# Start of each matmul phase reordered: hi/lo product order in the first unit, position of the norm statistics, and matching reordering on ScalarE and VectorE

A Trainium2 kernel in raw Bass, reviewed for correctness before it was run.

## The reference

~~~python
import jax, jax.numpy as jnp
from jax import lax
import numpy as np
D_MODEL = 1024
BATCH = 1
SEQ = 512
DEPTH = 2
N_META = 16
BLOCK = 128
HEAD_DIM = 64
RWKV_WIDTH = D_MODEL // 2
FOX_WIDTH = D_MODEL - RWKV_WIDTH
RWKV_HEADS = RWKV_WIDTH // HEAD_DIM
FOX_HEADS = FOX_WIDTH // HEAD_DIM
D_FF = 2816
LORA_DECAY = 64
LORA_A = 64
LORA_V = 32
LORA_G = 160
NORM_EPS = 1e-6
LNX_EPS = 64e-5
NEG_INF = -1e30
N_RWKV_COLS = 3 * RWKV_WIDTH + LORA_DECAY + LORA_A + LORA_G
N_FOX_COLS = 3 * FOX_WIDTH + FOX_HEADS
N_COLS = N_RWKV_COLS + N_FOX_COLS
kernel_name = 'hybrid_rwkv7_fox_macaron_trunk'
def _split(t, sizes):
    return jnp.split(t, np.cumsum(sizes)[:-1].tolist(), axis=-1)
def rms_norm(x, g):
    xf = x.astype(jnp.float32)
    y = xf * lax.rsqrt(jnp.mean(xf * xf, axis=-1, keepdims=True) + NORM_EPS)
    return (y * g.astype(jnp.float32)).astype(x.dtype)
def swiglu(x, w_in, w_out):
    gate, up = jnp.split(x @ w_in, 2, axis=-1)
    return (jax.nn.silu(gate) * up) @ w_out
def token_shift(y, mu):
    prev = jnp.pad(y, ((0, 0), (1, 0), (0, 0)))[:, :-1]
    return y + (prev - y) * mu
def rwkv7_scan(r, decay, k, v, kk, a):
    def step(S, inp):
        r_t, w_t, k_t, v_t, kk_t, a_t = inp
        sa = jnp.einsum('bhvk,bhk->bhv', S, -kk_t)
        S = S * w_t[:, :, None, :] + sa[..., None] * (kk_t * a_t)[:, :, None, :] + v_t[..., None] * k_t[:, :, None, :]
        return S, jnp.einsum('bhvk,bhk->bhv', S, r_t)
    b, _, h, n = r.shape
    s0 = jnp.zeros((b, h, n, n), jnp.float32)
    xs = tuple(jnp.moveaxis(t, 1, 0) for t in (r, decay, k, v, kk, a))
    _, out = lax.scan(step, s0, xs)
    return jnp.moveaxis(out, 0, 1)
def fox_attention(q, k, v, log_f):
    b, L, h, dh = q.shape
    n_blocks = -(-L // BLOCK)
    lp = n_blocks * BLOCK
    pad = lp - L
    c = jnp.cumsum(log_f, axis=1)
    def lpad(t):
        return jnp.pad(t, ((0, 0), (pad, 0)) + ((0, 0),) * (t.ndim - 2))
    qp, kp, vp, cp = lpad(q), lpad(k), lpad(v), lpad(c)
    k_bhkd = kp.transpose(0, 2, 1, 3)
    v_bhkd = vp.transpose(0, 2, 1, 3)
    c_key = cp.transpose(0, 2, 1)
    q_blocks = jnp.moveaxis(qp.reshape(b, n_blocks, BLOCK, h, dh), 1, 0)
    c_blocks = jnp.moveaxis(cp.reshape(b, n_blocks, BLOCK, h), 1, 0)
    key_pos = jnp.arange(lp)
    key_valid = key_pos >= pad
    scale = dh ** -0.5
    def one_block(args):
        i, qb, cb = args
        s = jnp.einsum('bqhd,bhkd->bhqk', qb, k_bhkd).astype(jnp.float32) * scale
        s = s + cb.transpose(0, 2, 1)[..., None] - c_key[:, :, None, :]
        q_pos = i * BLOCK + jnp.arange(BLOCK)
        mask = (key_pos[None, :] <= q_pos[:, None]) & key_valid[None, :]
        p = jax.nn.softmax(jnp.where(mask, s, NEG_INF), axis=-1)
        return jnp.einsum('bhqk,bhkd->bqhd', p.astype(v_bhkd.dtype), v_bhkd)
    out = lax.map(one_block, (jnp.arange(n_blocks), q_blocks, c_blocks))
    return jnp.moveaxis(out, 0, 1).reshape(b, lp, h, dh)[:, pad:]
def token_mixer(u, w_proj, mu, vres, v_first, decay_up, decay_bias, iclr_up, iclr_bias, gate_up,
                k_k, k_a, r_k, ln_x_w, ln_x_b, forget_bias, fox_out_gain, w_out):
    b, L, _ = u.shape
    y = u @ w_proj
    r, k, v, wd, ad, gd = _split(token_shift(y[..., :N_RWKV_COLS], mu),
                                 [RWKV_WIDTH] * 3 + [LORA_DECAY, LORA_A, LORA_G])
    qf, kf, vf, fl = _split(y[..., N_RWKV_COLS:N_COLS], [FOX_WIDTH] * 3 + [FOX_HEADS])
    w_log = -jax.nn.softplus(-(decay_bias + jnp.tanh(wd) @ decay_up)) - 0.5
    decay = jnp.exp(-jnp.exp(w_log.astype(jnp.float32)))
    a = jax.nn.sigmoid(iclr_bias + ad @ iclr_up)
    g = jax.nn.sigmoid(gd) @ gate_up
    if vres is None:
        v_first = v
    else:
        mu_v, v_up, v_bias = vres
        vd = token_shift(y[..., N_COLS:], mu_v)
        v = v + (v_first - v) * jax.nn.sigmoid(v_bias + vd @ v_up)
    def heads(t):
        return t.reshape(b, L, RWKV_HEADS, HEAD_DIM).astype(jnp.float32)
    kk = heads(k * k_k)
    kk = kk / jnp.maximum(jnp.linalg.norm(kk, axis=-1, keepdims=True), 1e-12)
    k = k * (1 + (a - 1) * k_a)
    rh, kh, vh = heads(r), heads(k), heads(v)
    o = rwkv7_scan(rh, heads(decay), kh, vh, kk, heads(a))
    o = (o - o.mean(-1, keepdims=True)) * lax.rsqrt(jnp.var(o, axis=-1, keepdims=True) + LNX_EPS)
    o = o.reshape(b, L, RWKV_WIDTH) * ln_x_w + ln_x_b
    bonus = (jnp.sum(rh * kh * r_k, axis=-1, keepdims=True) * vh).reshape(b, L, RWKV_WIDTH)
    o_rwkv = ((o + bonus) * g).astype(u.dtype)
    def fh(t):
        return t.reshape(b, L, FOX_HEADS, HEAD_DIM)
    log_f = jax.nn.log_sigmoid((fl + forget_bias).astype(jnp.float32))
    of = fox_attention(fh(qf), fh(kf), fh(vf), log_f).astype(jnp.float32)
    of = of * lax.rsqrt(jnp.mean(of * of, axis=-1, keepdims=True) + NORM_EPS)
    o_fox = (of.reshape(b, L, FOX_WIDTH) * fox_out_gain).astype(u.dtype)
    return jnp.concatenate([o_rwkv, o_fox], axis=-1) @ w_out, v_first
def setup_inputs(seed: int = 0) -> dict:
    key = jax.random.key(seed)
    ks = jax.random.split(key, 24)
    f32 = jnp.float32
    def nrm(k, shape, scale):
        return jax.random.normal(k, shape, f32) * scale
    def unif(k, shape, lo, hi):
        return jax.random.uniform(k, shape, f32, lo, hi)
    dm1 = DEPTH - 1
    return {
        'x': nrm(ks[0], (BATCH, SEQ, D_MODEL), 1.0),
        'meta_tokens': nrm(ks[1], (N_META, D_MODEL), 1.0),
        'norm_gains': 1.0 + nrm(ks[2], (DEPTH, 6, D_MODEL), 0.02),
        'ffn_w_in': nrm(ks[3], (DEPTH, 2, D_MODEL, 2 * D_FF), D_MODEL ** -0.5),
        'ffn_w_out': nrm(ks[4], (DEPTH, 2, D_FF, D_MODEL), D_FF ** -0.5),
        'w_in': nrm(ks[5], (DEPTH, D_MODEL, N_COLS), D_MODEL ** -0.5),
        'w_in_vres': nrm(ks[6], (dm1, D_MODEL, LORA_V), D_MODEL ** -0.5),
        'shift_mu': unif(ks[7], (DEPTH, N_RWKV_COLS), 0.0, 1.0),
        'shift_mu_vres': unif(ks[8], (dm1, LORA_V), 0.0, 1.0),
        'decay_up': nrm(ks[9], (DEPTH, LORA_DECAY, RWKV_WIDTH), 0.1),
        'decay_bias': unif(ks[10], (DEPTH, RWKV_WIDTH), -6.0, -1.0),
        'iclr_up': nrm(ks[11], (DEPTH, LORA_A, RWKV_WIDTH), 0.5 * LORA_A ** -0.5),
        'iclr_bias': nrm(ks[12], (DEPTH, RWKV_WIDTH), 0.1),
        'gate_up': nrm(ks[13], (DEPTH, LORA_G, RWKV_WIDTH), LORA_G ** -0.5),
        'vres_up': nrm(ks[14], (dm1, LORA_V, RWKV_WIDTH), 0.5 * LORA_V ** -0.5),
        'vres_bias': 1.0 + nrm(ks[15], (dm1, RWKV_WIDTH), 0.1),
        'k_k': 0.85 + nrm(ks[16], (DEPTH, RWKV_WIDTH), 0.02),
        'k_a': 1.0 + nrm(ks[17], (DEPTH, RWKV_WIDTH), 0.02),
        'r_k': nrm(ks[18], (DEPTH, RWKV_HEADS, HEAD_DIM), 0.1),
        'ln_x_w': 1.0 + nrm(ks[19], (DEPTH, RWKV_WIDTH), 0.02),
        'ln_x_b': nrm(ks[20], (DEPTH, RWKV_WIDTH), 0.02),
        'forget_bias': unif(ks[21], (DEPTH, FOX_HEADS), 1.0, 6.0),
        'fox_out_gain': 1.0 + nrm(ks[22], (DEPTH, FOX_WIDTH), 0.02),
        'w_out': nrm(ks[23], (DEPTH, D_MODEL, D_MODEL), D_MODEL ** -0.5),
    }
def reference(x, meta_tokens, norm_gains, ffn_w_in, ffn_w_out, w_in, w_in_vres, shift_mu, shift_mu_vres,
              decay_up, decay_bias, iclr_up, iclr_bias, gate_up, vres_up, vres_bias, k_k, k_a, r_k,
              ln_x_w, ln_x_b, forget_bias, fox_out_gain, w_out):
    b = x.shape[0]
    meta = jnp.broadcast_to(meta_tokens[None].astype(x.dtype), (b, N_META, D_MODEL))
    h = jnp.concatenate([meta, x], axis=1)
    v_first = None
    for i in range(DEPTH):
        g = norm_gains[i]
        h = h + 0.5 * rms_norm(swiglu(rms_norm(h, g[0]), ffn_w_in[i, 0], ffn_w_out[i, 0]), g[1])
        if i == 0:
            w_proj, vres = w_in[0], None
        else:
            w_proj = jnp.concatenate([w_in[i], w_in_vres[i - 1]], axis=1)
            vres = (shift_mu_vres[i - 1], vres_up[i - 1], vres_bias[i - 1])
        m, v_first = token_mixer(rms_norm(h, g[2]), w_proj, shift_mu[i], vres, v_first,
                                 decay_up[i], decay_bias[i], iclr_up[i], iclr_bias[i], gate_up[i],
                                 k_k[i], k_a[i], r_k[i], ln_x_w[i], ln_x_b[i], forget_bias[i],
                                 fox_out_gain[i], w_out[i])
        h = h + rms_norm(m, g[3])
        h = h + 0.5 * rms_norm(swiglu(rms_norm(h, g[4]), ffn_w_in[i, 1], ffn_w_out[i, 1]), g[5])
    return h[:, N_META:]
_drawn_inputs = setup_inputs
def setup_inputs(seed=0):
    import zlib
    import numpy as np
    out = dict(_drawn_inputs(seed))
    spreads = {}
    factors = {'shift_mu_vres': 29.776,
     'iclr_bias': 3.054,
     'vres_bias': 142.48,
     'k_k': 29.22,
     'k_a': 5.579,
     'ln_x_w': 27.061,
     'ln_x_b': 59.755,
     'fox_out_gain': 12.986,
     'w_in_vres': 8.0,
     'vres_up': 8.0}
    for name, (base, spread) in spreads.items():
        noise = np.random.default_rng([zlib.crc32(name.encode()), seed]).standard_normal(out[name].shape)
        drawn = base * np.exp(spread * noise) if base else spread * noise
        out[name] = __import__('jax').numpy.asarray(drawn.astype(out[name].dtype))
    for name, factor in factors.items():
        out[name] = (out[name] * factor).astype(out[name].dtype)
    return out
~~~

## The kernel before

This version passed the check below.

Parts that the change does not touch are left out, as marked.

~~~python
from contextlib import ExitStack
import numpy as np
import concourse.bass as bass
from concourse import mybir
D_MODEL = 1024
SEQ = 512
N_META = 16
DEPTH = 2
D_FF = 2816
HEAD = 64
WIDTH = 512
P = 128
T = SEQ + N_META
HT = T // 2
DT = D_MODEL // P
WT = WIDTH // P
FT = D_FF // P
FH = FT // 2
CHUNK = 64
N_CHUNK = -(-T // CHUNK)
LAST = T - (N_CHUNK - 1) * CHUNK
QT = [0, 107, 214, 321, 428, 528]
NQ = len(QT) - 1
HEADS = WIDTH // HEAD
NORM_EPS = 1e-6
LNX_EPS = 64e-5
DECAY = float(np.exp(-0.5))
NEG = -1e30
POOL_TILES = (0, 2, 4)
UNIT = 16 * P
OUT_UNIT = FH * P
FFN_UNITS = 2 * (FH + DT)
PROJ_UNITS = 14
WO_UNITS = DT // 2
LAYER_UNITS = 2 * FFN_UNITS + PROJ_UNITS + WO_UNITS
QF, KF, VF, R, K, V, WA, GD, MISC = 0, 4, 8, 12, 16, 20, 24, 25, 26
N_TILES = 27
FORGET_ROW = 64
GAIN, MU = 0, 6 * DT
DBIAS = MU + N_TILES - R
IBIAS, VBIAS, KKG, KAG, RKG, LNW, LNB, FOXG = (DBIAS + WT * n for n in range(1, 9))
FBIAS = FOXG + WT
N_PAR = FBIAS + 1
LEVELS = 6
IDENT, ONES, HEADSUM, CAUSAL, PAIRMASK = 0, 128, 256, 384, 512
LEVEL = PAIRMASK + 256
RESET = LEVEL + LEVELS * P
N_CONST = RESET + T
F32 = mybir.dt.float32
F32R = mybir.dt.float32r
ALU = mybir.AluOpType
ACT = mybir.ActivationFunctionType
AX = mybir.AxisListType
def build(nc, h_in, ffn_in, ffn_out, proj, w_out, lora, params, consts, out):
    ctx = ExitStack()
    with ctx:
        def sb(name, shape, dt=F32):
            return ctx.enter_context(nc.sbuf_tensor(name, shape, dt))
        def sem(name):
            return ctx.enter_context(nc.semaphore(name))
# ... lines 61 to 72 left out
        with ExitStack() as low:
            def lo_sb(name, shape, dt=F32):
                return low.enter_context(nc.sbuf_tensor(name, shape, dt))
# ... lines 76 to 92 left out
        with ExitStack() as f:
            def ff_sb(name, shape, dt=F32):
                return f.enter_context(nc.sbuf_tensor(name, shape, dt))
# ... lines 96 to 107 left out
        ps = ctx.enter_context(nc.psum_tensor("ps", [P, 8, 512], F32))
# ... lines 109 to 136 left out
        ident4 = spread(ident, WT)
        def pair(b):
            return ps[:, b:b + 2, 0:HT]
        def halves(ap):
            return ap.rearrange("p (a t) -> p a t", a=2)
        raw_loaded = [sem("raw_loaded0"), sem("raw_loaded1")]
# ... lines 143 to 253 left out
        def unit_base(l, phase):
            return l * LAYER_UNITS + {"a": 0, "proj": FFN_UNITS, "wo": FFN_UNITS + PROJ_UNITS,
                                      "b": FFN_UNITS + PROJ_UNITS + WO_UNITS}[phase]
        def slot(base, k):
            return (base + k) % 2
        def units(eng, n, body, first=0):
            turns = max(n - 3, 0) // 2
            body(first, 0)
# ... lines 262 to 272 left out
        PIECES = (2, 1, 1, 1, 1, 1, 1, 1, 1, 1, 1, 1, 1, 2, 2)
# ... lines 274 to 281 left out
        def norm_bank(l, n):
            if n % 2 == 0:
                return 4 * (1 - unit_base(l, ("a", "proj", "b")[n // 2]) % 2)
            end = (unit_base(l, "a") + FFN_UNITS, unit_base(l, "wo") + WO_UNITS, unit_base(l, "b") + FFN_UNITS)[n // 2]
            return 4 * (end % 2)
        def post_count(l, n):
            return DT * (3 * l + {0: 0, 1: 1, 3: 2}[n])
        block = ctx.enter_context(nc.Block())
        @block.sync
        def _(sp):
            def load(source, cols, base, k, i=0):
                u = i * 2 + k
                wait(sp, w_split, u + (base - 1))
                sp.dma_start(raw[:, slot(base, k), 0:cols], source(u)).then_inc(raw_loaded[slot(base, k)], 16)
            def ffn(l, which, f):
                for fh in range(2):
                    base = unit_base(l, which) + fh * (FH + DT)
                    units(sp, FH, lambda k, i: load(lambda u: ffn_in[f, u + fh * FH], UNIT, base, k, i))
                    units(sp, DT, lambda k, i: load(lambda u: ffn_out[f, fh, u], OUT_UNIT, base + FH, k, i))
            sp.dma_start(prm[:, :], params).then_inc(small_loaded, 16)
            for l in range(DEPTH):
                ffn(l, "a", 2 * l)
                units(sp, PROJ_UNITS, lambda k, i: load(lambda u: proj[l, u], UNIT, unit_base(l, "proj"), k, i))
                sp.wait_ge(evacuated, unit_base(l, "wo"))
                sp.dma_start(lora_w, lora[l, :, 0:3 * WIDTH]).then_inc(lora_loaded, 16)
                sp.wait_ge(att_read, WT * NQ * (l + 1))
                sp.dma_start(gate_w, lora[l, :, 3 * WIDTH:5 * WIDTH]).then_inc(gate_loaded, 16)
                units(sp, WO_UNITS, lambda k, i: load(lambda u: w_out[l, u], UNIT, unit_base(l, "wo"), k, i))
                ffn(l, "b", 2 * l + 1)
            sp.wait_ge(h_ready, DT * 3 * DEPTH)
            sp.dma_start(out, h[:, :, N_META:T]).then_inc(stored, 16)
            sp.wait_ge(stored, 16)
        @block.tensor
        def _(pe):
            def product(out_ap, w, x, first=True, last=True):
                return pe.matmul(out_ap, w, x, start=first, stop=last)
            def gemm(q, n_m, n_k, xh, xl, before=None):
                for m in range(n_m):
                    for k in range(n_k):
                        if before is not None and m == 0:
                            before(k)
                        cols = slice((m * n_k + k) * P, (m * n_k + k + 1) * P)
                        for n, (w, x) in enumerate(((w_hi, xh), (w_hi, xl), (w_lo, xh))):
                            for half in range(2):
                                ins = product(ps[:, 4 * q + 2 * m + half, 0:HT], w[:, q, cols],
                                              x[:, k, half * HT:(half + 1) * HT],
                                              k == 0 and n == 0, k == n_k - 1 and n == 2)
                    yield ins
            def start_unit(u, base):
                pe.wait_ge(w_split, u + (base + 1))
                wait(pe, evacuated, u + (base - 1))
            def both(bank, w, x, first=True, last=True):
                for half in range(2):
                    ins = product(ps[:, bank + half, 0:HT], w, x[:, half * HT:(half + 1) * HT], first, last)
                return ins
            def statistics(l, n, units_before):
                s = 6 * l + n
                pe.wait_ge(sq_ready, DT * (s + 1))
                pe.wait_ge(acc_added, (DT - 1) * (s + 1))
                wait(pe, evacuated, units_before)
                both(norm_bank(l, n), ones, acc).then_inc(stat_done, 1)
            def operand(g):
                return lambda k: pe.wait_ge(x_lo_ready, DT * g + k + 1)
            def ffn(l, which, f, g, n):
                for fh in range(2):
                    base = unit_base(l, which) + fh * (FH + DT)
                    def unit_in(k, i):
                        u = i * 2 + k
                        first = fh == 0 and k == 0
                        if fh == 0 and k == 1:
                            pe.wait_ge(root_ready, 6 * l + n + 1)
                        start_unit(u, base)
                        gate, up = gemm(slot(base, k), 2, DT, x_hi, x_lo, operand(g) if first else None), None
                        next(gate).then_inc(gate_done, 1)
                        next(gate).then_inc(unit_done, 1)
                        if first:
                            statistics(l, n, base)
                    def unit_out(k, i):
                        start_unit(i * 2 + k, base + FH)
                        before = (lambda kt: pe.wait_ge(hid_lo_ready, FH * (2 * f + fh) + kt + 1)) if k == 0 else None
                        next(gemm(slot(base + FH, k), 1, FH, hid_hi, hid_lo, before)).then_inc(unit_done, 1)
                    units(pe, FH, unit_in)
                    units(pe, DT, unit_out)
                statistics(l, n + 1, unit_base(l, which) + FFN_UNITS)
                pe.wait_ge(root_ready, 6 * l + n + 2)
            def projection(l):
                base = unit_base(l, "proj")
                def unit(k, i):
                    if k == 1:
                        pe.wait_ge(root_ready, 6 * l + 3)
                    start_unit(i * 2 + k, base)
                    for ins in gemm(slot(base, k), 1 if k == PROJ_UNITS - 1 else 2, DT, x_hi, x_lo, operand(4 * l + 1) if k == 0 else None):
                        pass
                    ins.then_inc(unit_done, 1)
                    if k == 0:
                        statistics(l, 2, base)
                units(pe, PROJ_UNITS, unit)
            def forget_gates(l):
                pe.wait_ge(evacuated, unit_base(l, "wo"))
                pe.wait_ge(c_ready, l + 1)
                for j in range(NQ):
                    n = QT[j + 1] - QT[j]
                    ins = pe.transpose(ps[0:n, 4 + j // 4, (j % 4) * P:(j % 4 + 1) * P], c_all[:, QT[j]:QT[j + 1]], ident)
                ins.then_inc(c_turned, 1)
                pe.wait_ge(c_tok_ready, l + 1)
            def attend(l, pr, n_piece):
                pairs = pr + l * WT
                step = pairs * (2 * NQ)
                def scores(s):
                    j, a = divmod(s, 2)
                    nk = QT[j + 1]
                    wide = nk > 512
                    if s < 2:
                        pe.wait_ge(q_ready, pairs * 2 + (a + 1))
                        pe.wait_ge(c_key_ready, pairs * 2 + 2)
                    else:
                        pe.wait_ge(score_read, step + (s if wide else s - 1))
                    for half, (c0, c1) in enumerate([(0, HT), (HT, T)] if wide else [(0, nk)]):
                        ins = product(ps[0:nk - QT[j], 4 + (half if wide else a), 0:c1 - c0], qz[:, a, QT[j]:nk],
                                      tiles[:, bass.ds((pr + KF) * T + c0, c1 - c0)])
                    ins.then_inc(scored, 1)
                def turn(s):
# ... lines 404 to 410 left out
                    for i in range(j + 1):
                        ni = QT[i + 1] - QT[i]
                        ins = product(ps[0:ni, 6, i * n:(i + 1) * n], prob[0:n, a, QT[i]:QT[i + 1]], diag[0:n, a, 0:n])
                    ins.then_inc(prob_turned, 1)
                def values(s):
                    j, a = divmod(s, 2)
                    n = QT[j + 1] - QT[j]
                    pe.wait_ge(prob_t_ready, step + (s + 1))
                    if a == 0 and j:
                        pe.wait_ge(att_read, pairs * NQ + j)
                    for i in range(j + 1):
                        ni = QT[i + 1] - QT[i]
                        ins = product(ps[:, 7, 0:n], vz[0:ni, a, i, :], prob_t[0:ni, a, i, 0:n],
                                      a == 0 and i == 0, a == 1 and i == j)
                    if a == 1:
# ... lines 426 to 448 left out
            def low_rank(l):
                pe.wait_ge(lora_loaded, 16 * (l + 1))
                pe.wait_ge(lora_in, 3 * (l + 1))
                for m in range(WT):
                    n = WT * l + m
                    todo = [(WA, decay_done, decay_sig, n), (WA, iclr_done, iclr_sig, n), (MISC, vres_done, vres_sig, n - WT)]
                    for i, (src, done, read, count) in enumerate(todo[:3 if l else 2]):
                        if m:
                            pe.wait_ge(read, count)
                        both(2 * i, lora_w[:, i * WIDTH + m * P:i * WIDTH + (m + 1) * P], tile(src)).then_inc(done, 1)
                    pe.wait_ge(ksq_ready, n + 1)
# ... lines 460 to 469 left out
            def chunks(l):
# ... lines 471 to 547 left out
                pair_loop(pe, pair_of_chunks)
                chunk(N_CHUNK - 1, 0, LAST, lambda place: None)
            def head_outputs(l):
                pe.wait_ge(state_ready, N_CHUNK * (l + 1))
# ... lines 552 to 562 left out
                def variance(m):
                    pe.wait_ge(osq_ready, WT * l + m + 1)
                    if m >= 2:
                        pe.wait_ge(oln_ready, WT * l + m - 1)
                    both(2 * (m % 2), headsum, aa[:, m, :]).then_inc(var_done, 1)
                def gate(m):
                    if m >= 2:
                        pe.wait_ge(o_ready, WT * l + m - 1)
                    b = 4 + 2 * (m % 2)
                    both(b, gate_w[:, m * P:(m + 1) * P], tile(GD), True, False)
                    both(b, gate_w[:, WIDTH + m * P:WIDTH + (m + 1) * P], tile(MISC), False, True).then_inc(g_done, 1)
                for m in (0, 1):
                    mean(m)
                for m in (0, 1):
                    fox_sum(m)
                for m in (2, 3):
                    mean(m)
                for m in (2, 3):
                    fox_sum(m)
                pe.wait_ge(oc_ready, WT * (l + 1))
                variance(0)
                variance(1)
                pe.wait_ge(fln_ready, WT * (l + 1))
                gate(0)
                gate(1)
                variance(2)
                variance(3)
                gate(2)
                gate(3)
            def mixer_out(l):
                base = unit_base(l, "wo")
                def unit(k, i):
                    start_unit(i * 2 + k, base)
                    if k == 0:
                        pe.wait_ge(o_ready, WT * (l + 1))
                    before = (lambda kt: pe.wait_ge(x_lo_ready, DT * (4 * l + 2) + 2 * (kt % WT) + 1 + (kt < WT))) if k == 0 else None
                    for ins in gemm(slot(base, k), 2, DT, x_hi, x_lo, before):
                        pass
                    ins.then_inc(unit_done, 1)
                units(pe, WO_UNITS, unit)
                statistics(l, 3, base + WO_UNITS)
                pe.wait_ge(root_ready, 6 * l + 4)
            pe.wait_ge(cst_loaded, 16)
            for l in range(DEPTH):
                ffn(l, "a", 2 * l, 4 * l, 0)
                projection(l)
                forget_gates(l)
                low_rank(l)
                chunks(l)
                head_outputs(l)
                mixer_out(l)
                ffn(l, "b", 2 * l + 1, 4 * l + 3, 4)
        @block.scalar
        def _(act):
            eps_pre, eps_half, eps_lnx, one = (eps[:, n:n + 1] for n in range(4))
            def copy(dst, src):
                return act.activation(dst, src, ACT.Copy)
            def split_hi(cols, base, k, i=0):
                u = i * 2 + k
                act.wait_ge(raw_loaded[slot(base, k)], i * 16 + 16 * ((base + k) // 2 + 1))
                wait(act, unit_done, u + (base - 1))
                copy(w_hi[:, slot(base, k), 0:cols], raw[:, slot(base, k), 0:cols]).then_inc(hi_ready, 1)
            def square(s, k, i, ap):
                if k == 0:
                    wait(act, stat_done, s)
                    act.activation(acc[:, :], ap, ACT.Square).then_inc(sq_ready, 1)
                else:
                    wait(act, acc_added, i * 2 + ((DT - 1) * s + max(k - 2, 0)))
                    act.activation(sqb[:, k % 2, :], ap, ACT.Square).then_inc(sq_ready, 1)
            def inverse_root(l, n, scale, bias):
                count = 6 * l + n + 1
                act.wait_ge(stat_done, count)
                act.activation(halves(root[:, :]), pair(norm_bank(l, n)), ACT.Ln, bias=bias, scale=scale).then_inc(root_ready, 1)
                act.wait_ge(root_ready, count)
                act.activation((rs_pre, rs_post)[n % 2][:, :], root[:, :], ACT.Exp, scale=-0.5).then_inc(rs_ready, 1)
            def prepare(l, g, n, units_before):
                wait(act, unit_done, units_before)
                for m in range(DT):
                    if post_count(l, g):
                        act.wait_ge(h_ready, post_count(l, g) - DT + m + 1)
                    else:
                        act.wait_ge(h_loaded[m], 16)
                    act.activation(x_hi[:, m, :], h[:, m, :], ACT.Copy, scale=par(l, GAIN + n * DT + m)).then_inc(x_hi_ready, 1)
                    square(6 * l + n, m, 0, h[:, m, :])
            def ffn(l, which, f, n):
                inverse_root(l, n, 1.0 / D_MODEL, eps_pre)
                for fh in range(2):
                    base = unit_base(l, which) + fh * (FH + DT)
                    def unit_in(k, i):
                        u, q = i * 2 + k, slot(base, k)
                        act.wait_ge(gs_ready, u + (FH * (2 * f + fh) + 1))
                        act.activation(sg[:, q, :], gs[:, q, :], ACT.Silu).then_inc(sg_ready, 1)
                        if k == FH - 1:
                            split_hi(OUT_UNIT, base, FH)
                        else:
                            split_hi(UNIT, base, k + 1, i)
                        act.wait_ge(hid_ready, u + (FH * (2 * f + fh) + 1))
                        copy(hid_hi[:, u, :], hid[:, q, :]).then_inc(hid_hi_ready, 1)
                    def unit_out(k, i):
                        u = i * 2 + k
                        if k < DT - 1:
                            split_hi(OUT_UNIT, base + FH, k + 1, i)
                        elif not (l == DEPTH - 1 and which == "b" and fh == 1):
                            split_hi(UNIT, base, FH + DT)
                        if fh == 1:
                            act.wait_ge(evacuated, u + (base + FH + 1))
                            square(6 * l + n + 1, k, i, y_ffn[:, u, :])
                    units(act, FH, unit_in)
                    units(act, DT, unit_out)
                inverse_root(l, n + 1, 4.0 / D_MODEL, eps_half)
            def projection(l):
                base = unit_base(l, "proj")
                inverse_root(l, 2, 1.0 / D_MODEL, eps_pre)
                def unit(k, i):
                    if k < PROJ_UNITS - 1:
                        split_hi(UNIT // 2 if k == PROJ_UNITS - 2 else UNIT, base, k + 1, i)
                units(act, PROJ_UNITS, unit)
            def forget_gates(l):
                row = slice(FORGET_ROW, FORGET_ROW + HEADS)
                act.wait_ge(fg_abs, l + 1)
                act.activation(fg[row, 1, :], fg[row, 1, :], ACT.Exp).then_inc(act_step, 1)
                act.wait_ge(act_step, l + 1)
                act.activation(fg[row, 1, :], fg[row, 1, :], ACT.Ln, bias=one[row, :]).then_inc(fg_exp, 1)
                act.wait_ge(c_turned, l + 1)
                for j in range(NQ):
                    n = QT[j + 1] - QT[j]
                    c0 = (j % 4) * P + FORGET_ROW
                    ins = copy(c_tok[0:n, j, :], ps[0:n, 4 + j // 4, c0:c0 + HEADS])
                ins.then_inc(c_tok_ready, 1)
            def attend(l, pr, n_piece):
                pairs = pr + l * WT
                step = pairs * (2 * NQ)
                def exponent(s):
                    j, a = divmod(s, 2)
                    n = QT[j + 1] - QT[j]
# ... lines 698 to 713 left out
                if n_piece == 0:
                    for a in range(2):
                        rows = slice(a * HEAD, (a + 1) * HEAD)
                        act.activation(qz[rows, a, :], tiles[rows, bass.ds((pr + QF) * T, T)], ACT.Copy, scale=HEAD ** -0.5).then_inc(q_ready, 1)
                    copy(v_pair[:, :], tiles[:, bass.ds((pr + VF) * T, T)]).then_inc(v_copied, 1)
                elif n_piece in (1, 3):
                    act.wait_ge(c_spread, pairs * 2 + (n_piece // 2 + 1))
                    copy(halves(c_key[:, n_piece // 2, :]), pair(4)).then_inc(c_key_ready, 1)
                elif n_piece == 2:
                    act.wait_ge(v_turned, pairs + 1)
# ... lines 724 to 736 left out
            def low_rank(l):
# ... lines 738 to 742 left out
                for m in range(WT):
# ... lines 744 to 747 left out
                    act.wait_ge(decay_done, n + 1)
                    act.activation(halves(ll[:, m, :]), pair(0), ACT.Sigmoid, bias=par(l, DBIAS + m)).then_inc(decay_sig, 1)
                    act.wait_ge(iclr_done, n + 1)
                    act.activation(halves(aa[:, m, :]), pair(2), ACT.Sigmoid, bias=par(l, IBIAS + m)).then_inc(iclr_sig, 1)
                    act.wait_ge(kmax_ready, n + 1)
                    act.activation(root[:, :], tmp[1], ACT.Sqrt).then_inc(kroot_ready, 1)
                    if l:
                        act.wait_ge(vres_done, n - WT + 1)
                        if m:
                            act.wait_ge(v_mixed, n - WT)
                        act.activation(halves(tmp[0]), pair(4), ACT.Sigmoid, bias=par(l, VBIAS + m)).then_inc(vres_sig, 1)
            def chunks(l):
                act.wait_ge(bonus_ready, WT * (l + 1))
# ... lines 761 to 807 left out
            def head_outputs(l):
                g, n = 4 * l + 2, WT * l
                def inv_root(dst, bank, bias, read):
                    act.activation(halves(dst), pair(bank), ACT.Ln, bias=bias, scale=1.0 / HEAD).then_inc(read, 1)
                act.wait_ge(mean_done, n + 1)
                for m in range(WT):
# ... lines 814 to 822 left out
                for m in range(WT):
                    act.wait_ge(var_done, n + m + 1)
                    inv_root(aa[:, m, :], 2 * (m % 2), eps_lnx, oln_ready)
                    act.wait_ge(oln_ready, n + m + 1)
                    act.activation(aa[:, m, :], aa[:, m, :], ACT.Exp, scale=-0.5).then_inc(ors_ready, 1)
                    if m:
                        operands(m - 1, g, n)
                operands(WT - 1, g, n)
            def operands(m, g, n):
                act.wait_ge(f_ready, n + m + 1)
                copy(x_hi[:, m + WT, :], tile(QF + m)).then_inc(x_hi_ready, 1)
                act.wait_ge(o_ready, n + m + 1)
                copy(x_hi[:, m, :], tile(R + m)).then_inc(x_hi_ready, 1)
            def mixer_out(l):
                base = unit_base(l, "wo")
# ... lines 838 to 869 left out
        def _(dve):
            links = [0]
            def link(ins):
                links[0] += 1
                ins.then_inc(dve_step, 1)
                dve.wait_ge(dve_step, links[0])
            def split_lo(cols, base, k, i=0):
                q = slot(base, k)
                dve.wait_ge(hi_ready, i * 2 + (base + k + 1))
                dve.tensor_tensor(w_lo[:, q, 0:cols], raw[:, q, 0:cols], w_hi[:, q, 0:cols], ALU.subtract).then_inc(w_split, 1)
            def x_lo_of(l, g, n, m):
                dve.wait_ge(x_hi_ready, DT * (4 * l + g) + m + 1)
                dve.scalar_tensor_tensor(x_lo[:, m, :], h[:, m, :], par(l, GAIN + n * DT + m), x_hi[:, m, :],
                                         ALU.mult, ALU.subtract).then_inc(x_lo_ready, 1)
            def update(l, post, y, following):
                by_pool, own = len(POOL_TILES) * (3 * l + post), (DT - len(POOL_TILES)) * (3 * l + post)
                dve.wait_ge(rs_ready, 6 * l + 2 * post + 2)
                def scale(m):
                    dve.tensor_tensor(y[:, m, :], y[:, m, :], rs_post[:, :], ALU.mult).then_inc(y_scaled_dve, 1)
                todo = [m for m in range(DT) if m not in POOL_TILES]
                scale(todo[0])
                for m in range(DT):
                    if m + 1 < len(todo):
                        scale(todo[m + 1])
                    if m in POOL_TILES:
                        by_pool += 1
                        dve.wait_ge(y_scaled, by_pool)
                    else:
                        own += 1
                        dve.wait_ge(y_scaled_dve, own)
                    dve.scalar_tensor_tensor(h[:, m, :], y[:, m, :], par(l, GAIN + (2 * post + 1) * DT + m), h[:, m, :],
                                             ALU.mult, ALU.add).then_inc(h_ready, 1)
                    if m and following:
                        x_lo_of(*following, m - 1)
                if following:
                    x_lo_of(*following, DT - 1)
            def ffn(l, which, f, n):
                dve.wait_ge(rs_ready, 6 * l + n + 1)
                for fh in range(2):
                    base = unit_base(l, which) + fh * (FH + DT)
                    def unit_in(k, i):
                        u, q = i * 2 + k, slot(base, k)
                        e = u + (FH * (2 * f + fh) + 1)
                        dve.wait_ge(gate_done, e)
                        dve.tensor_tensor(halves(gs[:, q, :]), pair(4 * q), halves(rs_pre[:, :]), ALU.mult).then_inc(gs_ready, 1)
                        if k == FH - 1:
                            split_lo(OUT_UNIT, base, FH)
                        else:
                            split_lo(UNIT, base, k + 1, i)
                        dve.wait_ge(unit_done, u + (base + 1))
                        dve.tensor_tensor(halves(us[:, q, :]), pair(4 * q + 2), halves(rs_pre[:, :]), ALU.mult).then_inc(evacuated, 1)
                        dve.wait_ge(hid_hi_ready, e)
                        dve.tensor_tensor(hid_lo[:, u, :], hid[:, q, :], hid_hi[:, u, :], ALU.subtract).then_inc(hid_lo_ready, 1)
                    def unit_out(k, i):
                        u, q = i * 2 + k, slot(base + FH, k)
                        if k < DT - 1:
                            split_lo(OUT_UNIT, base + FH, k + 1, i)
                        elif not (l == DEPTH - 1 and which == "b" and fh == 1):
                            split_lo(UNIT, base, FH + DT)
                        dve.wait_ge(unit_done, u + (base + FH + 1))
                        if fh == 0:
                            dve.tensor_copy(halves(y_ffn[:, u, :]), pair(4 * q)).then_inc(evacuated, 1)
                        else:
                            dve.tensor_tensor(halves(y_ffn[:, u, :]), pair(4 * q), halves(y_ffn[:, u, :]), ALU.add).then_inc(evacuated, 1)
                    units(dve, FH, unit_in)
                    units(dve, DT, unit_out)
            def projection(l):
                base = unit_base(l, "proj")
                dve.wait_ge(rs_ready, 6 * l + 3)
                def next_split(k, i):
                    if k < PROJ_UNITS - 1:
                        split_lo(UNIT // 2 if k == PROJ_UNITS - 2 else UNIT, base, k + 1, i)
                def heads_unit(k, i):
                    next_split(k, i)
                    dve.wait_ge(unit_done, i * 2 + (base + k + 1))
                    for j in range(2):
                        dst = tiles[:, bass.ds((i * 4 + (2 * k + j)) * T, T)] if not isinstance(i, int) else tile(2 * k + j)
                        ins = dve.tensor_tensor(halves(dst), pair(4 * slot(base, k) + 2 * j), halves(rs_pre[:, :]), ALU.mult)
                    ins.then_inc(evacuated, 1)
                def shifted_unit(k, i):
                    single = k == PROJ_UNITS - 1
                    next_split(k, i)
                    u = i * 2 + k
                    dve.wait_ge(unit_done, u + (base + 1))
                    wait(dve, tiles_ready, i * 4 + (15 * l + 2 * k - R))
                    for j in range(1 if single else 2):
                        ins = dve.tensor_tensor(halves(shifted[j][:, 1:T + 1]), pair(4 * slot(base, k) + 2 * j), halves(rs_pre[:, :]), ALU.mult)
                    ins.then_inc(evacuated, 1)
                    for j in range(1 if single else 2):
                        number = 2 * k + j - R
                        dve.wait_ge(delta_ready, i * 4 + (15 * l + number + 1))
                        if isinstance(i, int):
                            dst, mu = tile(R + number), par(l, MU + number)
                        else:
# ... lines 964 to 968 left out
                units(dve, R // 2, heads_unit)
                units(dve, PROJ_UNITS - R // 2, shifted_unit, R // 2)
            def forget_gates(l):
                row = slice(FORGET_ROW, FORGET_ROW + HEADS)
                link(dve.memset(c_all[:, :], 0.0))
                dve.wait_ge(tiles_ready, 15 * (l + 1))
                link(dve.tensor_scalar(fg[row, 0, :], tile(MISC)[row, :], par(l, FBIAS, FORGET_ROW, FORGET_ROW + HEADS), None, ALU.add))
                dve.scalar_tensor_tensor(fg[row, 1, :], fg[row, 0, :], -1.0, fg[row, 0, :], ALU.mult, ALU.min).then_inc(fg_abs, 1)
                dve.wait_ge(fg_exp, l + 1)
# ... lines 978 to 980 left out
            def attend(l, pr, n_piece):
# ... lines 982 to 1000 left out
                def scale(s):
# ... lines 1002 to 1006 left out
                    if s >= 2:
                        dve.wait_ge(prob_turned, step + (s - 1))
                    dve.tensor_scalar(diag[0:n, a, 0:n], cst[0:n, IDENT:IDENT + n], inv_sum[0:n, a:a + 1], None, ALU.mult).then_inc(diag_ready, 1)
                if n_piece == 0:
                    for a in range(2):
# ... lines 1012 to 1026 left out
            def low_rank(l):
                for m in range(WT):
# ... lines 1029 to 1032 left out
                    dve.wait_ge(knorm_done, n + 1)
                    dve.tensor_scalar(halves(tmp[1]), pair(6), 1e-24, None, ALU.max).then_inc(kmax_ready, 1)
                    dve.wait_ge(kroot_ready, n + 1)
                    link(dve.reciprocal(tmp[2], root[:, :]))
# ... lines 1037 to 1051 left out
                for m in range(WT):
                    n = WT * l + m
                    dve.wait_ge(bonus_done, n + 1)
                    dve.tensor_tensor(halves(bonus[:, m, :]), pair(2 * (m % 2)), halves(tile(V + m)), ALU.mult).then_inc(bonus_ready, 1)
                dve.wait_ge(bonus_ready, WT * (l + 1))
            def chunks(l):
# ... lines 1058 to 1110 left out
            def head_outputs(l):
                g, n = 4 * l + 2, WT * l
                def lows(m):
                    for i, (src, k) in enumerate(((tile(QF + m), m + WT), (tile(R + m), m))):
                        dve.wait_ge(x_hi_ready, DT * g + 2 * m + i + 1)
                        dve.tensor_tensor(x_lo[:, k, :], src, x_hi[:, k, :], ALU.subtract).then_inc(x_lo_ready, 1)
                for m in range(WT):
                    dve.wait_ge(mean_done, n + m + 1)
                    dve.scalar_tensor_tensor(halves(tile(R + m)), pair(2 * (m % 2)), -1.0 / HEAD, halves(tile(R + m)), ALU.mult, ALU.add).then_inc(oc_ready, 1)
                for m in range(WT):
                    o, of = tile(R + m), tile(QF + m)
# ... lines 1122 to 1127 left out
                    dve.wait_ge(g_done, n + m + 1)
                    dve.tensor_tensor(halves(o), halves(o), pair(4 + 2 * (m % 2)), ALU.mult).then_inc(o_ready, 1)
                    if m:
                        lows(m - 1)
                lows(WT - 1)
            def mixer_out(l):
                base = unit_base(l, "wo")
                for k in range(WO_UNITS):
                    q = slot(base, k)
                    split_lo(UNIT, base, k + 1)
                    dve.wait_ge(unit_done, base + k + 1)
                    for j in range(2):
                        ins = dve.tensor_copy(halves(y_mix[:, 2 * k + j, :]), pair(4 * q + 2 * j))
# ... lines 1141 to 1165 left out
        def _(pool):
            def add_squares(s, k, i=0):
# ... lines 1168 to 1170 left out
                pool.wait_ge(sq_ready, i * 2 + (DT * s + k + 1))
                wait(pool, acc_added, count - 1)
                pool.tensor_tensor(acc[:, :], acc[:, :], sqb[:, k % 2, :], ALU.add).then_inc(acc_added, 1)
            def ffn(l, which, f, n):
                for m in range(DT):
                    add_squares(6 * l + n, m)
                for fh in range(2):
                    base = unit_base(l, which) + fh * (FH + DT)
                    def unit_in(k, i):
                        u, q = i * 2 + k, slot(base, k)
                        pool.wait_ge(sg_ready, u + (FH * (2 * f + fh) + 1))
                        pool.wait_ge(evacuated, u + (base + 1))
                        pool.tensor_tensor(hid[:, q, :], sg[:, q, :], us[:, q, :], ALU.mult).then_inc(hid_ready, 1)
                    units(pool, FH, unit_in)
                    if fh == 1:
                        units(pool, DT, lambda k, i: add_squares(6 * l + n + 1, k, i))
            def scale_y(l, post, y):
                pool.wait_ge(rs_ready, 6 * l + 2 * post + 2)
                for m in POOL_TILES:
                    pool.tensor_tensor(y[:, m, :], y[:, m, :], rs_post[:, :], ALU.mult).then_inc(y_scaled, 1)
# ... lines 1191 to 1245 left out
_OUT = (P, DT, SEQ)
# ... lines 1247 to 1304 left out
def kernel(**inputs):
# ... lines 1306 to 1309 left out
    args = [nc.dram_tensor(f"in_{k}", a.shape, F32, kind="ExternalInput").ap() for k, a in arrays.items()]
    out = nc.dram_tensor("out_h", _OUT, F32, kind="ExternalOutput").ap()
# ... lines 1312 to 1316 left out
~~~

## The change

The change lets TensorE start each FFN, projection and mixer-output phase earlier. The first unit runs every product that needs only `x_hi`, then the `x_lo` products, so it no longer waits for the low halves at its start. The norm statistics move from after unit 0 to the middle of unit 1, so the squares and their sums have longer to finish behind matmuls. ScalarE and VectorE now split unit 1's weights before they wait for the inverse root, and the mixer output starts as soon as banks 0-3 are free.

~~~diff
--- before.py
+++ after.py
@@ -326,8 +326,25 @@
                                 ins = product(ps[:, 4 * q + 2 * m + half, 0:HT], w[:, q, cols],
                                               x[:, k, half * HT:(half + 1) * HT],
                                               k == 0 and n == 0, k == n_k - 1 and n == 2)
                     yield ins
+            def first_gemm(q, xh, xl, hi_ready_for, lo_ready_for, order=tuple(range(DT))):
+                def two(m, k, w, x, start, stop):
+                    cols = slice((m * DT + k) * P, (m * DT + k + 1) * P)
+                    for half in range(2):
+                        ins = product(ps[:, 4 * q + 2 * m + half, 0:HT], w[:, q, cols], x[:, k, half * HT:(half + 1) * HT], start, stop)
+                    return ins
+                for k in order:
+                    hi_ready_for(k)
+                    for m in range(2):
+                        two(m, k, w_hi, xh, k == order[0], False)
+                        two(m, k, w_lo, xh, False, False)
+                for m in range(2):
+                    for k in order:
+                        if m == 0:
+                            lo_ready_for(k)
+                        ins = two(m, k, w_hi, xl, False, k == order[-1])
+                    yield ins
             def start_unit(u, base):
                 pe.wait_ge(w_split, u + (base + 1))
                 wait(pe, evacuated, u + (base - 1))
             def both(bank, w, x, first=True, last=True):
@@ -340,23 +357,24 @@
                 pe.wait_ge(acc_added, (DT - 1) * (s + 1))
                 wait(pe, evacuated, units_before)
                 both(norm_bank(l, n), ones, acc).then_inc(stat_done, 1)
             def operand(g):
-                return lambda k: pe.wait_ge(x_lo_ready, DT * g + k + 1)
+                return lambda k: pe.wait_ge(x_hi_ready, DT * g + k + 1), lambda k: pe.wait_ge(x_lo_ready, DT * g + k + 1)
             def ffn(l, which, f, g, n):
                 for fh in range(2):
                     base = unit_base(l, which) + fh * (FH + DT)
                     def unit_in(k, i):
                         u = i * 2 + k
-                        first = fh == 0 and k == 0
+                        start_unit(u, base)
+                        if fh == 0 and k == 0:
+                            products = first_gemm(slot(base, k), x_hi, x_lo, *operand(g))
+                        else:
+                            products = gemm(slot(base, k), 2, DT, x_hi, x_lo)
+                        next(products).then_inc(gate_done, 1)
                         if fh == 0 and k == 1:
+                            statistics(l, n, base)
                             pe.wait_ge(root_ready, 6 * l + n + 1)
-                        start_unit(u, base)
-                        gate, up = gemm(slot(base, k), 2, DT, x_hi, x_lo, operand(g) if first else None), None
-                        next(gate).then_inc(gate_done, 1)
-                        next(gate).then_inc(unit_done, 1)
-                        if first:
-                            statistics(l, n, base)
+                        next(products).then_inc(unit_done, 1)
                     def unit_out(k, i):
                         start_unit(i * 2 + k, base + FH)
                         before = (lambda kt: pe.wait_ge(hid_lo_ready, FH * (2 * f + fh) + kt + 1)) if k == 0 else None
                         next(gemm(slot(base + FH, k), 1, FH, hid_hi, hid_lo, before)).then_inc(unit_done, 1)
@@ -366,16 +384,18 @@
                 pe.wait_ge(root_ready, 6 * l + n + 2)
             def projection(l):
                 base = unit_base(l, "proj")
                 def unit(k, i):
-                    if k == 1:
-                        pe.wait_ge(root_ready, 6 * l + 3)
                     start_unit(i * 2 + k, base)
-                    for ins in gemm(slot(base, k), 1 if k == PROJ_UNITS - 1 else 2, DT, x_hi, x_lo, operand(4 * l + 1) if k == 0 else None):
-                        pass
+                    if k == 0:
+                        products = first_gemm(slot(base, k), x_hi, x_lo, *operand(4 * l + 1))
+                    else:
+                        products = gemm(slot(base, k), 1 if k == PROJ_UNITS - 1 else 2, DT, x_hi, x_lo)
+                    for m, ins in enumerate(products):
+                        if k == 1 and m == 0:
+                            statistics(l, 2, base)
+                            pe.wait_ge(root_ready, 6 * l + 3)
                     ins.then_inc(unit_done, 1)
-                    if k == 0:
-                        statistics(l, 2, base)
                 units(pe, PROJ_UNITS, unit)
             def forget_gates(l):
                 pe.wait_ge(evacuated, unit_base(l, "wo"))
                 pe.wait_ge(c_ready, l + 1)
@@ -590,14 +610,23 @@
                 gate(2)
                 gate(3)
             def mixer_out(l):
                 base = unit_base(l, "wo")
+                order = [m + first for m in range(WT) for first in (WT, 0)]
                 def unit(k, i):
                     start_unit(i * 2 + k, base)
                     if k == 0:
-                        pe.wait_ge(o_ready, WT * (l + 1))
-                    before = (lambda kt: pe.wait_ge(x_lo_ready, DT * (4 * l + 2) + 2 * (kt % WT) + 1 + (kt < WT))) if k == 0 else None
-                    for ins in gemm(slot(base, k), 2, DT, x_hi, x_lo, before):
+                        pe.wait_ge(oln_ready, WT * (l + 1))
+                        if slot(base, 0) == 1:
+                            pe.wait_ge(o_ready, WT * (l + 1))
+                        count = {kt: DT * (4 * l + 2) + n + 1 for n, kt in enumerate(order)}
+                        products = first_gemm(slot(base, k), x_hi, x_lo, lambda kt: pe.wait_ge(x_hi_ready, count[kt]),
+                                              lambda kt: pe.wait_ge(x_lo_ready, count[kt]), order)
+                    else:
+                        if k == 1:
+                            pe.wait_ge(o_ready, WT * (l + 1))
+                        products = gemm(slot(base, k), 2, DT, x_hi, x_lo)
+                    for ins in products:
                         pass
                     ins.then_inc(unit_done, 1)
                 units(pe, WO_UNITS, unit)
                 statistics(l, 3, base + WO_UNITS)
@@ -644,19 +673,20 @@
                         act.wait_ge(h_loaded[m], 16)
                     act.activation(x_hi[:, m, :], h[:, m, :], ACT.Copy, scale=par(l, GAIN + n * DT + m)).then_inc(x_hi_ready, 1)
                     square(6 * l + n, m, 0, h[:, m, :])
             def ffn(l, which, f, n):
-                inverse_root(l, n, 1.0 / D_MODEL, eps_pre)
                 for fh in range(2):
                     base = unit_base(l, which) + fh * (FH + DT)
                     def unit_in(k, i):
                         u, q = i * 2 + k, slot(base, k)
-                        act.wait_ge(gs_ready, u + (FH * (2 * f + fh) + 1))
-                        act.activation(sg[:, q, :], gs[:, q, :], ACT.Silu).then_inc(sg_ready, 1)
                         if k == FH - 1:
                             split_hi(OUT_UNIT, base, FH)
                         else:
                             split_hi(UNIT, base, k + 1, i)
+                        if fh == 0 and k == 0:
+                            inverse_root(l, n, 1.0 / D_MODEL, eps_pre)
+                        act.wait_ge(gs_ready, u + (FH * (2 * f + fh) + 1))
+                        act.activation(sg[:, q, :], gs[:, q, :], ACT.Silu).then_inc(sg_ready, 1)
                         act.wait_ge(hid_ready, u + (FH * (2 * f + fh) + 1))
                         copy(hid_hi[:, u, :], hid[:, q, :]).then_inc(hid_hi_ready, 1)
                     def unit_out(k, i):
                         u = i * 2 + k
@@ -671,12 +701,13 @@
                     units(act, DT, unit_out)
                 inverse_root(l, n + 1, 4.0 / D_MODEL, eps_half)
             def projection(l):
                 base = unit_base(l, "proj")
-                inverse_root(l, 2, 1.0 / D_MODEL, eps_pre)
                 def unit(k, i):
                     if k < PROJ_UNITS - 1:
                         split_hi(UNIT // 2 if k == PROJ_UNITS - 2 else UNIT, base, k + 1, i)
+                    if k == 0:
+                        inverse_root(l, 2, 1.0 / D_MODEL, eps_pre)
                 units(act, PROJ_UNITS, unit)
             def forget_gates(l):
                 row = slice(FORGET_ROW, FORGET_ROW + HEADS)
                 act.wait_ge(fg_abs, l + 1)
@@ -903,20 +934,21 @@
                         x_lo_of(*following, m - 1)
                 if following:
                     x_lo_of(*following, DT - 1)
             def ffn(l, which, f, n):
-                dve.wait_ge(rs_ready, 6 * l + n + 1)
                 for fh in range(2):
                     base = unit_base(l, which) + fh * (FH + DT)
                     def unit_in(k, i):
                         u, q = i * 2 + k, slot(base, k)
                         e = u + (FH * (2 * f + fh) + 1)
-                        dve.wait_ge(gate_done, e)
-                        dve.tensor_tensor(halves(gs[:, q, :]), pair(4 * q), halves(rs_pre[:, :]), ALU.mult).then_inc(gs_ready, 1)
                         if k == FH - 1:
                             split_lo(OUT_UNIT, base, FH)
                         else:
                             split_lo(UNIT, base, k + 1, i)
+                        dve.wait_ge(gate_done, e)
+                        if fh == 0 and k == 0:
+                            dve.wait_ge(rs_ready, 6 * l + n + 1)
+                        dve.tensor_tensor(halves(gs[:, q, :]), pair(4 * q), halves(rs_pre[:, :]), ALU.mult).then_inc(gs_ready, 1)
                         dve.wait_ge(unit_done, u + (base + 1))
                         dve.tensor_tensor(halves(us[:, q, :]), pair(4 * q + 2), halves(rs_pre[:, :]), ALU.mult).then_inc(evacuated, 1)
                         dve.wait_ge(hid_hi_ready, e)
                         dve.tensor_tensor(hid_lo[:, u, :], hid[:, q, :], hid_hi[:, u, :], ALU.subtract).then_inc(hid_lo_ready, 1)
@@ -934,15 +966,16 @@
                     units(dve, FH, unit_in)
                     units(dve, DT, unit_out)
             def projection(l):
                 base = unit_base(l, "proj")
-                dve.wait_ge(rs_ready, 6 * l + 3)
                 def next_split(k, i):
                     if k < PROJ_UNITS - 1:
                         split_lo(UNIT // 2 if k == PROJ_UNITS - 2 else UNIT, base, k + 1, i)
                 def heads_unit(k, i):
                     next_split(k, i)
                     dve.wait_ge(unit_done, i * 2 + (base + k + 1))
+                    if k == 0:
+                        dve.wait_ge(rs_ready, 6 * l + 3)
                     for j in range(2):
                         dst = tiles[:, bass.ds((i * 4 + (2 * k + j)) * T, T)] if not isinstance(i, int) else tile(2 * k + j)
                         ins = dve.tensor_tensor(halves(dst), pair(4 * slot(base, k) + 2 * j), halves(rs_pre[:, :]), ALU.mult)
                     ins.then_inc(evacuated, 1)
~~~

## The check

The check is the build for the chip, then a run in the instruction-level simulator with its race detector on. The run must end, and the outputs must be finite and agree with the reference within bounds. The ways it can end:

A. it passes
B. a data race: two accesses to the same memory (SBUF, PSUM or DRAM) that nothing orders, a PSUM bank conflict among them
C. a semaphore race: a wait that different increments can meet, or an increment or clear that is not ordered with a wait and can change what the wait sees
D. deadlock or hang: instructions wait on each other for ever, whether the build finds the cycle, the simulator stops, or the run times out
E. NaN or inf turns up in an output or on the way
F. wrong values: finite, but they differ from the reference by more than the check allows
G. a read of memory that was never written or still holds another tile's data, or an access out of bounds
H. the build refuses the kernel: no space, an operand or instruction that the hardware rules do not allow, or a check of the builder such as low-precision accumulation
I. the chip stops the program with an error

## The review, before the run

**Unit numbers.** `FFN_UNITS` = 2·(11+8) = 38, `PROJ_UNITS` = 14, `WO_UNITS` = 4 and `LAYER_UNITS` = 94. Every `unit_base` is even: 0, 38, 52, 56, and the same plus 94. So `slot(base, 0)` is 0 and `slot(base, 1)` is 1 in every phase with `fh == 0`.

**PSUM banks around the statistics (least trusted).** For even `n`, `norm_bank` returns `4 * (1 - unit_base(...) % 2)` = 4. `statistics` therefore writes banks 4 and 5 through `both(norm_bank(l, n), ones, acc)` with start set. The change leaves `norm_bank` alone.
- Before, this ran after unit 0 (banks 0-3) and before unit 1, when banks 4-7 were empty.
- Now, at `k == 1`, `next(products).then_inc(gate_done, 1)` first runs `gemm` for m=0 with q=1. Its output is `ps[:, 4 * q + 2 * m + half, 0:HT]`, which is banks 4 and 5.
- `statistics(l, n, base)` then overwrites columns 0:264 of those same banks. The second `next(products)` fills only banks 6 and 7, so the gate is never recomputed.

**Could VectorE save the gate first?** No. In unit 0 it waits on `rs_ready`, which needs `stat_done`, before it reads any PSUM in this phase. Its read of `pair(4 * q)` for unit 1 comes later still and finds the sum of squares.

**Size of the error.** Each entry is about 1024·rms², so after `rs_pre` the gate is about 1024·rms in all 128 rows. The true gate is of order one. Silu passes 1024 unchanged, so 128 hidden features are about a thousand times too large and dominate the FFN output before its post norm.

**Projection.** It has the same collision: unit 1, m=0 is tile 2, a pair of FoX query heads, and it becomes the scaled statistic. The fault occurs at `n` = 0, 2 and 4 of both layers. All values stay finite, because softmax and the post norms bound them.

**Is the overwrite a race?** The gate and statistics writes are both on TensorE, in order. ScalarE reads after `stat_done`, and TensorE waits for `root_ready` before m=1. VectorE's read follows `rs_ready` or `unit_done`. All of it is ordered, so the detector has nothing to report.

The middle of `units` is not shown. If `k == 1` were traced inside its hardware loop, statistics would repeat each trip and race with the later gate reads. That leaves a smaller chance for B.

**Deadlock.** Unit 1 needs `w_split` ≥ base+2. `split_hi` and `split_lo` for unit 1 now precede the waits on `stat_done` and `rs_ready`, so the chain split, unit 1 gate, statistics, root, VectorE closes without a cycle. `split_hi` of unit 1 waits for `unit_done` ≥ base, which frees slot 1.

**`first_gemm`.** Each (m, half) has its own bank. Start is set once, on the first `w_hi`·`xh`, and stop on the last `w_hi`·`xl`. All three product kinds are present for all eight k. Safe.

**Operand counts.** `x_hi_ready` and `x_lo_ready` each rise by 8 per g. The mixer order 4,0,5,1,6,2,7,3 matches `operands` and `lows`, and `n + 1` equals the old count formula. Safe.

**Mixer banks.** Unit 0 writes banks 0-3. `oln_ready` ≥ 4(l+1) covers the variance reads, and `oc_ready` was already waited on for the means. Unit 1 waits for all of `o_ready` before reusing the gate banks 4-7. Safe.

**`acc`, `rs_pre`, `gs`, `us`.** The next `acc` write waits on `stat_done`. `rs_pre` is rewritten only after `evacuated` ≥ base. The `gs` and `us` reuse still follows `hid_hi_ready`. Safe.

**Shapes and build.** No new buffers, and each output of 264 fp32 fits a bank. Safe.

Chances: A 2%, B 8%, C 1%, D 3%, E 1%, F 83%, G 1%, H 0.5%, I 0.5%.
Forecast: F.

## The result

The version gave wrong values.

~~~text
output 0 (1, 512, 1024): relative error 1.056e+00 (under 2e-2 is asked for); farthest at (0, 110, 604): -6.340153694152832 for 3.821007490158081
~~~

## The repair

A later version passed the same check. Against the failing version:

~~~diff
--- before.py
+++ after.py
@@ -275,19 +275,19 @@
             start = second * sum(PIECES) + sum(PIECES[:place])
             return range(start, min(start + PIECES[place], 5 + 6 * NQ))
         def step_piece(n):
             return divmod(n - 5, 3)
         def wait(eng, semaphore, value):
             if not isinstance(value, int) or value > 0:
                 eng.wait_ge(semaphore, value)
         def norm_bank(l, n):
             if n % 2 == 0:
-                return 4 * (1 - unit_base(l, ("a", "proj", "b")[n // 2]) % 2)
+                return 4 * (1 - unit_base(l, ("a", "proj", "b")[n // 2]) % 2) + 2
             end = (unit_base(l, "a") + FFN_UNITS, unit_base(l, "wo") + WO_UNITS, unit_base(l, "b") + FFN_UNITS)[n // 2]
             return 4 * (end % 2)
         def post_count(l, n):
             return DT * (3 * l + {0: 0, 1: 1, 3: 2}[n])
         block = ctx.enter_context(nc.Block())
         @block.sync
         def _(sp):
             def load(source, cols, base, k, i=0):
                 u = i * 2 + k
~~~

## Why

**The fault.** The change moves `statistics(l, n, base)` into unit 1, between that unit's two halves, but `norm_bank` still returns the bank chosen for the old position. For even `n` it gives `4 * (1 - unit_base(l, ("a", "proj", "b")[n // 2]) % 2)`. The bases are 0, 38, 56 in layer 0 and 94, 132, 150 in layer 1, all even, so the result is always 4. `both` then writes banks 4 and 5, 264 columns each, with `first=True`.

Unit 1 has slot 1. Its m=0 products go to `ps[:, 4 * q + 2 * m + half, 0:HT]`, which is banks 4 and 5 at the same columns.

**Order of events in an FFN:**
1. TensorE finishes unit 0 in banks 0-3.
2. It runs unit 1's gate into banks 4 and 5 and increments `gate_done`.
3. `statistics` overwrites banks 4 and 5 with the column sums of `acc`.
4. ScalarE reads them for the inverse root. TensorE waits for `root_ready` and writes unit 1's other half into banks 6 and 7.
5. VectorE, which waited for `rs_ready` before its first gate read, reads `pair(4 * q)` for unit 1 and receives the statistic.

VectorE cannot take the gate earlier. `rs_ready` depends on `stat_done`, which comes after the overwrite. Each of these accesses is ordered, and the check reported wrong values and no race.

**Size.** The statistic is about 1024·rms². Multiplied by `rs_pre`, about 1/rms, it is about 1024·rms in all 128 rows, where a gate of order one belongs. Silu leaves such a number nearly unchanged, so unit 1's 128 of the 2816 hidden features are far too large. In the projection, unit 1's first tile, number 2 in `QF`, is replaced in the same way. This happens at `n` = 0, 2 and 4 of both layers. A relative error of 1.056 against a bound of 2e-2 fits a fault of this size. The magnitudes are worked out from the code; no intermediate tensor was printed (not run).

**Why the earlier version passed.** Statistics ran after unit 0, when banks 4 and 5 held nothing that was still wanted. TensorE waited for `root_ready` before unit 1 overwrote them.

**The repair.** One expression changes: the even case gains `+ 2`, so statistics use banks 6 and 7. Unit 1 has not written these at that point. Its `start_unit` and the `wait(pe, evacuated, units_before)` in `statistics` both require `evacuated` ≥ base, so the previous user of slot 1 is finished.

ScalarE reads the new place through the same `norm_bank`. TensorE waits for `root_ready` before m=1 writes banks 6 and 7, and m=1's first matmul has start set, so nothing of the statistic remains. The unit's first half in banks 4 and 5 survives. This is a cure, because the destroyed data is no longer touched.

The other lines of that hunk are context. The odd case is unchanged: its ends are all even, so it stays in banks 0 and 1, after the phase's units.

`first_gemm`, the new mixer order, and the moved splits and waits on ScalarE and VectorE remain as they were, and that version passes. None of them caused the failure.

**Not settled.** No run separates the FFN overwrite from the projection overwrite, so their shares of the error are unknown.

## On a chip

The fault would do the same harm on a chip: unit 1's gate and, in the projection, unit 1's first tile would be replaced by the norm statistic, and the overwrite itself would raise no error (not run on a chip). This rests on the code, where one engine makes both writes in order, and on the Trainium skill's page "PSUM — Partial Sum Buffer", which says matmul writes land in issue order and that a matmul with the start flag overwrites its output.

## The review in hindsight

The review forecast F and named the cause. The deciding step was evaluating `norm_bank` with real numbers, with all bases even and the result 4, and setting that beside `ps[:, 4 * q + 2 * m + half, 0:HT]` for q=1 and m=0, which is banks 4 and 5.

It then asked whether VectorE could save the gate before the overwrite, and closed that through `rs_ready` and `stat_done`. The same reasoning told F from B: every access is ordered, so only a comparison of values could object.

The 8% kept for B rested on the part of `units` that is left out, where `k == 1` might have been traced in a loop. The repaired version keeps statistics at `k == 1` and passes, which speaks against that. The review's clearance of `first_gemm`, the operand counts and the mixer banks agrees with the passing run, since none of those lines changed.

## What to carry to other kernels

When a step that borrows a PSUM bank is moved to another point in the order, work out its bank number again and list what is live in that bank at the new point. A bank that is free between two units may hold a finished but unread result in the middle of one. When the same engine makes both writes and every read is ordered behind semaphores, a race detector can stay silent, and in the run the loss may show only in the comparison with a reference.
